# A change to a kernel

A Trainium2 kernel in raw Bass. Each change is traced through the code before it is run; then its result is given, and at the end why.

## The inputs

From the reference program:

~~~python
D_MODEL = 1024
BATCH = 1
SEQ = 256
DEPTH = 2
CHUNK = 64
HEAD_DIM = 64
ROT_DIM = HEAD_DIM // 4
ROPE_THETA = 500000.0
N_HEADS_A = 6
N_HEADS_B = 5
N_HEADS_C = 5
WIDTH_A = N_HEADS_A * HEAD_DIM
WIDTH_B = N_HEADS_B * HEAD_DIM
WIDTH_C = N_HEADS_C * HEAD_DIM
MIX_WIDTH = WIDTH_A + WIDTH_B + WIDTH_C
IDX_HEADS = 8
IDX_DIM = 64
TOPK_MAX = 256
PREV_CHUNKS = 8
BAND = (PREV_CHUNKS + 1) * CHUNK
REL_CLIP = 128
Q_BLOCK = 128
N_BRANCH = 3
FFN_HIDDEN = -(-8 * D_MODEL // (3 * 256)) * 256
RMS_EPS = 1e-6
FORGET_BIAS_LO = 2.0
FORGET_BIAS_HI = 6.0
SPLIT_SIZES = (WIDTH_A, WIDTH_A, WIDTH_A, IDX_HEADS * IDX_DIM, IDX_DIM, IDX_HEADS,
               3 * WIDTH_B, 3 * WIDTH_C, N_HEADS_C, N_BRANCH * D_MODEL)
IN_WIDTH = sum(SPLIT_SIZES)
N_MIXERS = 2
MOBA_HEADS = 16
MOBA_BLOCK = 256
MOBA_TOPK = 3
MOBA_Q_CHUNK = 32
DIL_GROUPS = ((128, 1), (512, 4), (2048, 16))
DIL_HEADS_PER_GROUP = 4
DIL_HEADS = DIL_HEADS_PER_GROUP * len(DIL_GROUPS)
DIL_BLOCK = 128
def setup_inputs(seed=0):
    out = dict(first_inputs(seed))
    for name, value in second_inputs(seed + 1).items():
        if name != "x":
            out[name + "_2"] = value
    return out
def setup_inputs(seed=0):
    import zlib
    import numpy as np
    out = dict(_drawn_inputs(seed))
    spreads = {}
    factors = {'ada_b': 3.32, 'norm1_g': 3.155}
    for name, (base, spread) in spreads.items():
        noise = np.random.default_rng([zlib.crc32(name.encode()), seed]).standard_normal(out[name].shape)
        drawn = base * np.exp(spread * noise) if base else spread * noise
        out[name] = __import__('jax').numpy.asarray(drawn.astype(out[name].dtype))
    for name, factor in factors.items():
        out[name] = (out[name] * factor).astype(out[name].dtype)
    return out
~~~

## The kernel

This version passes the check below. Parts that the changes do not touch are left out, as marked.

~~~python
from contextlib import ExitStack
import numpy as np
import concourse.bass as bass
from concourse import mybir
F32 = mybir.dt.float32
F32R = mybir.dt.float32r
I32 = mybir.dt.int32
ALU = mybir.AluOpType
ACT = mybir.ActivationFunctionType
AX_X = mybir.AxisListType.X
P = 128
S = 256
NT = S // P
D = 1024
KT = D // P
CW = 512
DEPTH = 2
DH = 64
CHUNK = 64
HA, HB, HC, HI = 6, 5, 5, 8
FFN = 2816
DFF = 4096
REL = 128
MOBA_H, DIL_H = 16, 12
DIL = ((128, 1), (512, 4), (2048, 16))
TOPK = S // 4
ALPHA = (2.0 * DEPTH) ** 0.25
RMS_EPS, LN_EPS = 1e-6, 1e-5
SCALE = DH ** -0.5
NEG = -1e30
IDX_OUT = -1e38
PICKED = -3e38
QA, KA, VA = 0, HA * DH, 2 * HA * DH
QI = 3 * HA * DH
KI = QI + HI * DH
WI = KI + DH
QB = WI + HI
QC = QB + HB * DH
KB, KC = QB + 2 * HB * DH, QB + 3 * HB * DH
VB, VC = QB + 4 * HB * DH, QB + 5 * HB * DH
FC = VC + HC * DH
GATE = FC + HC
PROJ_W = GATE + 1
IN_W = GATE + 3 * D
N_PROJ = -(-PROJ_W // CW)
N_GATE = 3 * D // CW
PROJ_SRC = (0, QB, QB + 5 * DH, QB + 10 * DH, QB + 15 * DH, QB + 20 * DH, QB + 25 * DH, FC, PROJ_W)
PROJ_DST = (0, QB, KB, VB, QC, KC, VC, FC)
def proj_pieces(j):
    out = []
    for a, b, d in zip(PROJ_SRC, PROJ_SRC[1:], PROJ_DST):
        lo, hi = max(a, j * CW), min(b, (j + 1) * CW)
        if lo >= hi:
            continue
        d += lo - a
        if out and out[-1][1] + out[-1][2] == d:
            out[-1][2] += hi - lo
        else:
            out.append([lo - j * CW, d, hi - lo])
    return out
NR = 5
# ... lines 62 to 68 stand in the diff
SPLIT = 4
def constants():
    p = np.arange(P)[:, None]
    k = np.arange(S)[None, :]
    d = P + p - k
    parts = [("ident", np.eye(P)), ("ones", np.ones((P, P))), ("eps", np.tile(np.array([[RMS_EPS, LN_EPS]]), (P, 1)))]
    rot = DH // 4
    inv = np.float32(500000.0) ** (-np.arange(0, rot, 2, dtype=np.float32) / np.float32(rot))
    parts.append(("inv", np.tile(inv.astype(np.float32)[None], (P, 1))))
    parts += [("causal", np.where(d >= 0, 0.0, NEG))]
    parts += [("band", np.where(k // CHUNK <= (P + p) // CHUNK, 0.0, NEG))]
    parts.append(("tri", np.where(P + p <= np.arange(3 * P)[None, :], 1 / SCALE, 0.0)))
    inv2 = (1.0 / (np.float32(10000.0) ** (np.arange(0, DH, 2, dtype=np.float32) / np.float32(DH)))).astype(np.float32)
    for t in range(NT):
        ang = ((t * P + p).astype(np.float32) * inv2[None]).astype(np.float32).astype(np.float64)
        parts.append((f"cc{t}", np.concatenate([np.cos(ang), np.cos(ang)], 1)))
        parts.append((f"ss{t}", np.concatenate([-np.sin(ang), np.sin(ang)], 1)))
    for g, (window, dil) in enumerate(DIL):
        parts.append((f"dil{g}", np.where((d >= 0) & (d <= window) & (d % dil == 0), 0.0, NEG)))
    at, cols = {}, 0
    for name, a in parts:
        at[name] = (cols, cols + a.shape[1])
        cols += a.shape[1]
    return np.concatenate([a for _, a in parts], 1).astype(np.float32), at
class Signal:
    def __init__(self, sem, name, book):
        self.sem, self.name, self.known, self.new = sem, name, book[0], book[1]
        self.count = 0
    def mark(self, event):
        self.count += 1
        self.new[self.name, event] = self.count
        return 1
    def at(self, event):
        return self.known[self.name, event] if self.known else 1
def plan():
    chunks, stream = [], []
    count = {"w": 0, "ada": 0, "vec": 0}
    pair = [0]
    def chunk(key, src, row0, ktiles, col0, ncols, steps=None):
        c = dict(key=key, kind="gemm", pair=pair[0] % 2, ncols=ncols, units=[])
        pair[0] += 1
        for k0 in range(0, ktiles, UNIT_K):
            n = min(UNIT_K, ktiles - k0)
            u = dict(kind="w", index=count["w"], n=n, ncols=ncols, src=(src, row0 + k0 * P, n, col0, ncols))
            u["tiles"] = [[(k0 + i, i)] for i in range(n)] if steps is None else steps[k0 // UNIT_K]
            count["w"] += 1
            c["units"].append(u)
        chunks.append(c)
        return c
    def vec(name, src, col0, ncols=CW):
        v = dict(kind="vec", index=count["vec"], name=name, src=(src, col0, ncols), ncols=ncols)
        count["vec"] += 1
        return v
    def ada(l, c):
        units = []
        for i in range(KT // UNIT_K):
            units.append(dict(kind="ada", index=count["ada"], l=l, c=c, i=i))
            count["ada"] += 1
        return dict(key=("ada", l, c), kind="ada", units=units, bank=FIRST_BANK.get((l, c), c % 2))
    def norm1_g(l, half):
        return vec(("norm1_g", l, half), ("norm1_g", l), half * CW)
    def ada_vecs(l, c):
        vs = [vec(("ada_b", l, c), ("ada_b", l), c * CW)]
        if c in (2, 3):
            vs.append(norm1_g(l, c - 2))
        if c in (8, 9):
            vs.append(vec(("norm2_g", l, c - 8), ("norm2_g", l), (c - 8) * CW))
        return vs
    def put(c, vec_args=None):
        stream.extend(c["units"][:-1])
        if vec_args:
            stream.append(vec(*vec_args))
        stream.append(c["units"][-1])
    def phase(parts, adas, summed=True, lead=0, tail=0):
        units = [(l, c, n) for l, c in adas for n in range(KT // UNIT_K)]
        made = {}
        total = sum(-(-args[3] // UNIT_K) for _, args in parts) - lead - tail
        seen = sent = 0
        for vec_args, args in parts:
            done = []
            c = chunk(*args)
            for n, u in enumerate(c["units"]):
                if vec_args and n == len(c["units"]) - 1:
                    stream.append(vec(*vec_args))
                stream.append(u)
                seen += 1
                while sent * total < (seen - lead) * len(units) and sent < len(units):
                    l, a, i = units[sent]
                    if i == 0:
                        made[l, a] = ada(l, a)
                    last_ = i == KT // UNIT_K - 1
                    if last_ and summed:
                        stream.extend(ada_vecs(l, a))
                    stream.append(made[l, a]["units"][i])
                    if last_:
                        done.append(made[l, a])
                    sent += 1
            if summed:
                chunks.extend(done)
        return list(made.values())
    scale0, shift0, scale1, shift1 = first = [ada(0, c) for c in (2, 0, 3, 1)]
    chunks.extend(first)
    stream.extend(scale0["units"] + [norm1_g(0, 0)] + shift0["units"])
    for l in range(DEPTH):
        parts = []
        for j in range(N_PROJ):
            n = min(CW, PROJ_W - j * CW)
            parts.append(((("b_in", l, j), ("b_in", l), j * CW, n), (("proj", l, j), ("w_in", l), 0, KT, j * CW, n)))
        if l == 0:
            (vec0, args0), (vec1, args1) = parts[:2]
            c0, c1 = chunk(*args0), chunk(*args1)
            stream.extend(c0["units"][0:2] + scale1["units"] + [norm1_g(0, 1)] + c1["units"][0:1] + shift1["units"][0:2])
            stream.extend(c1["units"][1:2] + shift1["units"][2:4])
            for c, v in ((c0, vec0), (c1, vec1)):
# ... lines 183 to 193 stand in the diff
                                  ("A", 0, 3, [[[(0, 0)], [(1, 1)]], [[(2, 0)]]])):
                put(chunk(("branch", l, cc, b), ("w_branch", l), k0 * P, kn, cc * CW, CW, steps=st))
        for cc in range(D // CW):
            put(chunk(("wout", l, cc), ("w_out", l), 0, KT, cc * CW, CW))
            if cc == 0:
                for a in late:
                    stream.extend(ada_vecs(*a["key"][1:]))
                chunks.extend(late)
        parts = []
        for j in range(-(-FFN // CW)):
            n = min(CW, FFN - j * CW)
            parts.append((None, (("ffg", l, j), ("w_ffn_in", l), 0, KT, j * CW, n)))
            parts.append((None, (("ffu", l, j), ("w_ffn_in", l), 0, KT, FFN + j * CW, n)))
        if l + 1 < DEPTH:
            parts.append((None, (("ffo", l, 0), ("w_ffn_out", l), 0, FFN // P, 0, CW)))
            phase(parts, [(l, 10), (l, 11)] + [(l + 1, c) for c in range(6)], lead=SPLIT, tail=3)
        else:
            phase(parts, [(l, 10), (l, 11)], lead=SPLIT, tail=8)
        for cc in range(1 if l + 1 < DEPTH else 0, D // CW):
            put(chunk(("ffo", l, cc), ("w_ffn_out", l), 0, FFN // P, cc * CW, CW))
    stream.extend(vec(("final_g", h), ("final_g",), h * CW) for h in range(2))
    for i in range(2):
        heads = (MOBA_H, DIL_H)[i]
        w = 3 * heads * DH
        for j in range(-(-w // CW)):
            n = min(CW, w - j * CW)
            put(chunk(("qkv", i, j), (("moba_w_qkv", "dil_w_qkv")[i],), 0, KT, j * CW, n))
        for cc in range(2):
            put(chunk(("wo", i, cc), (("moba_w_o", "dil_w_o")[i],), 0, heads * DH // P, cc * CW, CW))
        stream.extend(vec((v, i, h), (v, i), h * CW) for h in range(2) for v in ("ln_mix_g", "ln_mix_b"))
        for j in range(DFF // CW):
            put(chunk(("mi", i, j), ("mlp_w_in", i), 0, KT, j * CW, CW))
        for cc in range(2):
            put(chunk(("mo", i, cc), ("mlp_w_out", i), 0, DFF // P, cc * CW, CW))
        stream.extend(vec((v, i, h), (v, i), h * CW) for h in range(2) for v in ("ln_mlp_g", "ln_mlp_b"))
    for n, v in enumerate(v for v in stream if v["kind"] == "vec"):
        v["index"] = n
    for kind in ("ada", "w"):
        for n, u in enumerate(u for u in stream if u["kind"] == kind):
            u["index"] = n
    last = {}
    for c in chunks:
        place = c["pair"] if c["kind"] == "gemm" else ("ada", c["bank"])
        c["before"] = last.get(place)
        last[place] = c["key"]
    return chunks, stream
def heads_one():
    out = [dict(kind="I", h=h, q=QI + h * DH, k=KI) for h in range(HI)]
    out += [dict(kind="B", h=h, q=QB + h * DH, k=KB + h * DH, v=VB + h * DH, o=(HA + h) * DH) for h in range(HB)]
    out += [dict(kind="C", h=h, q=QC + h * DH, k=KC + h * DH, v=VC + h * DH, o=(HA + HB + h) * DH) for h in range(HC)]
    out += [dict(kind="A", h=h, q=QA + h * DH, k=KA + h * DH, v=VA + h * DH, o=h * DH) for h in range(HA)]
    return out
def heads_two(i):
    n = (MOBA_H, DIL_H)[i]
    kind = "MD"[i]
    return [dict(kind=kind, h=h, q=h * DH, k=(n + h) * DH, v=(2 * n + h) * DH, o=h * DH) for h in range(n)]
def build(nc, dram, out, cat, book):
    with ExitStack() as ctx:
        program(nc, ctx, dram, out, cat, book)
def program(nc, ctx, dram, out, cat, book):
    chunks, stream = plan()
    by_key = {c["key"]: c for c in chunks}
    vec_of = {i["name"]: i for i in stream if i["kind"] == "vec"}
# ... lines 257 to 261 left out
    ada_ring = [i for i in ring if i["kind"] == "ada"]
    first_homes = ("rows",) * NPR + ("gates",) * NG + ("upper",) * NU
    def home_of(u):
        n = ada_ring.index(u)
        return first_homes[n] if n < len(first_homes) else ADA_HOME[u["l"]][u["c"]]
    for home, size in (("gates", NG), ("masks", NC), ("mod", 1), ("rows", NPR), ("upper", NU)):
# ... lines 268 to 304 left out
        t, at = place(name, shape, at=free_at[0])
# ... lines 306 to 330 left out
    RB, _ = place("rel_rows", [DEPTH * HB, 2 * REL + 1], at=cm_at)
    RE, _ = place("rel_extended", [DEPTH * HB, 3 * P], at=cm_at + 2048)
    assert max(top) <= nc.sbuf_usable_end, (max(top), nc.sbuf_usable_end)
    scratch = nc.dram_tensor("rel_scratch", [DEPTH * HB, 3 * P], F32)
# ... lines 335 to 364 left out
    ada_in = {"gates": [sem(f"ada_in{i}") for i in range(NG)], "masks": [sem(f"ada_in_2_{i}") for i in range(NC)],
              "rows": [sem(f"ada_in_3_{i}") for i in range(NPR)], "upper": [sem(f"ada_in_4_{i}") for i in range(NU)],
              "mod": [sem("ada_in_5")]}
# ... lines 368 to 379 left out
    drained = signal("drained")
# ... lines 381 to 398 left out
    pool_chain = signal("pool_chain")
# ... lines 400 to 407 left out
    def ada_raw(u):
        if u["home"] == "mod":
            return MOD[:, 10 * CW:12 * CW].rearrange("p (k n) -> p k n", k=UNIT_K)
        return {"gates": ADA_G, "masks": ADA_M, "rows": ADA_P, "upper": ADA_U}[u["home"]][:, u["slot"], :, :]
    def ada_done_by(u):
        return ada_pooled if u["home"] == "mod" else ada_used
# ... lines 414 to 418 left out
    def freed_by(vec):
        what, *ix = vec["name"]
        if what == "norm1_g" and ix[0] == 0:
            return gained, ix[1]
        if what in ("norm1_g", "norm2_g"):
            return drained, ("ada", ix[0], ix[1] + (2 if what == "norm1_g" else 8))
        if what in ("ada_b", "b_in", "b_gate"):
            return drained, ({"ada_b": "ada", "b_in": "proj", "b_gate": "gate"}[what], *ix)
        return vec_used, vec["name"]
    block = ctx.enter_context(nc.Block())
    @block.sync
    def _(sp):
        sp.dma_start(COND, dram["c"].rearrange("b (p k) -> (b p) k", p=P)).then_inc(c_in, 16)
        sp.dma_start(CON[:, 0:n_early], dram["constants"][:, 0:n_early]).then_inc(const_in, 16)
        for item in stream:
            if item["kind"] == "vec":
                n = item["index"]
                if n >= NV:
                    signal_, event = freed_by(vectors[n - NV])
                    sp.wait_ge(signal_.sem, signal_.at(event))
                (name, *ix), col0, ncols = item["src"]
                a = dram[name]
                row = (a[ix[0]:ix[0] + 1, :] if ix else a.rearrange("(a n) -> a n", a=1))[:, col0:col0 + ncols]
                sp.dma_start(VEC[:, n % NV, 0:ncols], row.to_broadcast([P, ncols])).then_inc(vec_in[n % NV], 16)
                continue
            old = item["evicts"]
            if old is not None and old["kind"] == "w":
                sp.wait_ge(lo_ready.sem, lo_ready.at((old["index"], old["n"] - 1)))
            elif old is not None:
                sp.wait_ge(ada_done_by(old).sem, ada_done_by(old).at(old["index"]))
            if item["kind"] == "ada":
                l, c, i = item["l"], item["c"], item["i"]
                if (l, c, i) == (1, 6, 0):
                    sp.wait_ge(drained.sem, drained.at(("ffo", 0, 1)))
                if (l, c, i) in ((0, 10, 0), (1, 10, 0)):
                    sp.wait_ge(headed.sem, headed.at((l, len(heads_one()) - 1)))
                if (l, c, i) == (0, 4, 0):
                    sp.dma_start(CON[:, n_early:n_const], dram["constants"][:, n_early:n_const]).then_inc(late_const_in, 16)
                if (l, c, i) == (0, 0, 0):
                    sp.dma_start(X[:, :, :], dram["x"][0].rearrange("(t p) d -> p t d", p=P)).then_inc(x_in, 16)
                src = dram["ada_w"][l].rearrange("(p k) n -> p k n", p=P)[:, i * UNIT_K:(i + 1) * UNIT_K, c * CW:(c + 1) * CW]
                sp.dma_start(ada_raw(item), src).then_inc(ada_in[item["home"]][item["slot"]], 16)
            else:
                src, row0, n, col0, ncols = item["src"]
                a = tile_rows(src)[row0:row0 + n * P, col0:col0 + ncols].rearrange("(k p) n -> p k n", p=P)
                key = item["index"]
                if key == dil_at:
                    sp.wait_ge(masked.sem, masked.at((DEPTH - 1, HI + HB + HC - 1)))
                    a0, b0 = cat["dil0"][0], cat["dil2"][1]
                    sp.dma_start(DILM[:, :, :], dram["constants"][:, a0:b0].rearrange("p (g k) -> p g k", g=3)).then_inc(dil_in, 16)
                sp.dma_start(RAW[:, item["slot"], 0:n, 0:ncols], a).then_inc(raw_in[item["slot"]], 16)
        for t in range(NT):
            if t == 0:
                sp.wait_ge(rows.sem, rows.at(("h", ("end2", 1), 0, 1)))
            else:
                sp.wait_ge(vec_used.sem, vec_used.at(("ln_mlp_b", 1, 1)))
            sp.dma_start(out[0, t * P:(t + 1) * P, :], X[:, t, :]).then_inc(out_in, 16)
        sp.wait_ge(out_in, 16 * NT)
    @block.gpsimd
    def _(pool):
        def gain_rows(half):
            pool.wait_ge(x_in, 16)
            g = vec_ready(pool, ("norm1_g", 0, half))
            cols = slice(half * CW, (half + 1) * CW)
# ... lines 483 to 489 stand in the diff
            total = MOD[:, u["c"] * CW:(u["c"] + 1) * CW]
            for k in range(UNIT_K):
                kt = u["i"] * UNIT_K + k
                part = ada_raw(u)[:, k, :]
                ins = pool.tensor_scalar(part if kt else total, part, COND[:, kt:kt + 1], None, ALU.mult)
                if kt:
                    ins.then_inc(pool_chain.sem, pool_chain.mark(("scaled", u["c"], kt)))
                    pool.wait_ge(pool_chain.sem, pool_chain.at(("scaled", u["c"], kt)))
                    ins = pool.tensor_tensor(total, total, part, ALU.add)
                if k < UNIT_K - 1:
                    ins.then_inc(pool_chain.sem, pool_chain.mark(("added", u["c"], kt)))
                    pool.wait_ge(pool_chain.sem, pool_chain.at(("added", u["c"], kt)))
            ins.then_inc(ada_pooled.sem, ada_pooled.mark(u["index"]))
            pool.wait_ge(ada_pooled.sem, ada_pooled.at(u["index"]))
        pool.memset(FIRST[32:64, CW:2 * CW], 0.0).then_inc(cleared.sem, cleared.mark("shift"))
        pool.memset(FIRST[32:64, 2 * CW:4 * CW], 1.0 / 32).then_inc(cleared.sem, cleared.mark("ones"))
        pool.wait_ge(cleared.sem, cleared.at("ones"))
        gain_rows(0)
        pool.wait_ge(rows.sem, rows.at("cond"))
        for u in (i for i in ring if i["kind"] == "w"):
            s, n, w = u["index"] % NH, u["n"], u["ncols"]
            if u["index"] == 2:
                gain_rows(1)
            pool.wait_ge(hi_ready.sem, hi_ready.at(u["index"]))
# ... lines 514 to 520 stand in the diff
        todo = [c for c in chunks]
        def pair_free(c):
            what, i, *half = c["before"]
            if half == [1] and what in ("wo", "mo") or c["before"] == ("ffo", 1, 1):
                pe.wait_ge(vec_used.sem, vec_used.at(("final_g", 1) if what == "ffo" else ({"wo": "ln_mix_b", "mo": "ln_mlp_b"}[what], i, 1)))
                return
            if c["before"][0] == "mi":
                pe.wait_ge(act_side.sem, act_side.at(("relu", *c["before"][1:])))
            else:
                pe.wait_ge(drained.sem, drained.at(c["before"]))
        def unit(c, i, A, tiles=range(NT), between=None):
            u = c["units"][i]
            if i == 0 and tiles[0] == 0 and c["before"] is not None:
                pair_free(c)
            s, w = u["index"] % NH, u["ncols"]
            nt = [(a, b) for tile in u["tiles"] for a, b in tile]
            for t in tiles:
                for m, (a, b) in enumerate(nt):
                    if m and between:
                        between()
                    if t == tiles[0]:
                        pe.wait_ge(lo_ready.sem, lo_ready.at((u["index"], b)))
                    xs = A[:, a, :, t * P:(t + 1) * P]
                    passes = ((0, HI_), (0, LO), (1, HI_))
                    for q, (part, W) in enumerate(passes):
                        ins = pe.matmul(BANK[2 * c["pair"] + t][:, 0:w], xs[:, part, :], W[:, s, b, 0:w],
                                        start=(i == 0 and m == 0 and q == 0),
                                        stop=(i == len(c["units"]) - 1 and m == len(nt) - 1 and q == 2))
            if tiles[-1] == NT - 1:
                ins.then_inc(unit_used.sem, unit_used.mark(u["index"]))
            elif i == len(c["units"]) - 1:
                ins.then_inc(product.sem, product.mark(("first tile", c["key"])))
        def ending(A, following=None):
            c = todo.pop(0)
            n = len(c["units"])
            for i in range(n - SPLIT):
                unit(c, i, A)
            for t in range(NT):
                for i in range(max(0, n - SPLIT), n):
                    last = following is not None and (t, i) == (NT - 1, n - 1)
                    unit(c, i, A, (t,), (lambda: turn_tile(*following[:2], 0, following[2])) if last else None)
            if following is not None:
                turn_tile(*following[:2], 1, following[2])
        def turn_tile(tag, src, n, ready):
            t, half = n // 2, n % 2
            if n >= 2:
                pe.wait_ge(turned_lo.sem, turned_lo.at((tag, "tile", n - 2)))
            signal_, event = ready(t, half)
            pe.wait_ge(signal_.sem, signal_.at(event))
            for j in range(4):
                ins = pe.transpose(BANK[(TQ, TP)[n % 2]][:, j * P:(j + 1) * P],
                                   src[:, t, (4 * half + j) * P:(4 * half + j + 1) * P], con("ident"))
            ins.then_inc(turned.sem, turned.mark((tag, "tile", n)))
        def beginning(tag, src, ready, A):
            c = todo.pop(0)
            assert len(c["units"]) == SPLIT
            for i in range(SPLIT):
                pe.wait_ge(turned_lo.sem, turned_lo.at((tag, "tile", i // 2)))
                unit(c, i, A, (0,))
                if i >= 2:
                    turn_tile(tag, src, i, ready)
            for i in range(SPLIT):
                pe.wait_ge(turned_lo.sem, turned_lo.at((tag, "tile", 2 + i // 2)))
# ... lines 584 to 589 left out
            pe.wait_ge(by.sem, by.at(c["units"][-1]["index"]))
            pe.matmul(BANK[SB_[c["bank"]]][:, :], con("ones"), MOD[:, n * CW:(n + 1) * CW],
                      start=True, stop=True).then_inc(product.sem, product.mark(c["key"]))
        def gemms(A, n=None, until=None):
            while todo and (todo[0]["key"][0] in until or todo[0]["kind"] == "ada"):
                c = todo.pop(0)
                if c["kind"] == "ada":
# ... lines 597 to 602 left out
            if n >= 2:
                pe.wait_ge(turned_lo.sem, turned_lo.at((tag, groups[n - 2])))
            signal_, event = ready(g)
            pe.wait_ge(signal_.sem, signal_.at(event))
            for t in range(NT):
                for j in range(min(2, ntiles - 2 * g)):
                    ins = pe.transpose(BANK[(TQ, TP)[n % 2]][:, (j * NT + t) * P:(j * NT + t + 1) * P],
                                       src[:, t, (2 * g + j) * P:(2 * g + j + 1) * P], con("ident"))
            ins.then_inc(turned.sem, turned.mark((tag, g)))
        def sums():
            while todo and todo[0]["kind"] == "ada":
                ada_sum(todo.pop(0))
        def turn_and_start(tag, src, ready, A, ntiles=KT, turned_before=0, between=None):
            n_groups = -(-ntiles // 2)
            c = todo.pop(0)
            for n in range(n_groups + 1):
                if between and n == 2:
                    ada_sum(between)
                if turned_before <= n < n_groups:
                    turn(tag, src, range(n_groups), n, ready, ntiles)
                if n:
                    pe.wait_ge(turned_lo.sem, turned_lo.at((tag, n - 1)))
                    unit(c, n - 1, A)
        def wide(tag, n, name, following):
            c = todo.pop(0)
            last = n - 1
            width = (FFN - last * CW if name == "ffo" else CW) // P
            for i in range(len(c["units"])):
                if i == 2 * last - 2:
                    turn_ffn(pe, turned, turned_lo, rows, drained, tag, last, width, BANK, TQ, TP, O, con)
                pe.wait_ge(turned_lo.sem, turned_lo.at((tag, i // 2, 1)))
                unit(c, i, AT)
            sums()
            ending(AT, following)
        def attention(tag, heads, src, weave, pipe):
            real = lambda h: 0 <= h < len(heads) and heads[h]["kind"] != "I"
            n_tp = len(pipe["tp"])
            def weigh_head(h):
                if real(h):
                    bank = BANK[pipe["tp"][h % n_tp]]
                    copied = p_turned_act if pipe["act_copies"] and h % 2 else p_turned
                    pe.wait_ge(copied.sem, copied.at((tag, h)))
                    v = heads[h]["v"]
                    pt = pipe["pt"][:, h % pipe["n_pt"], :]
                    pe.matmul(bank[:, 384:448], pt[:, 0:P], src[:, 0, v:v + DH], start=True, stop=True)
                    pe.matmul(bank[:, 448:512], pt[:, P:2 * P], src[:, 0, v:v + DH], start=True, stop=False)
                    pe.matmul(bank[:, 448:512], pt[:, 2 * P:3 * P], src[:, 1, v:v + DH], start=False, stop=True)\
                        .then_inc(headed.sem, headed.mark((tag, h)))
            def turn_head(h):
                if real(h):
                    pe.wait_ge(exped.sem, exped.at((tag, h)))
                    if real(h - n_tp):
                        pe.wait_ge(head_out.sem, head_out.at((tag, h - n_tp)))
                    bank = BANK[pipe["tp"][h % n_tp]]
                    for at, cols in ((0, slice(S, S + P)), (P, slice(0, P)), (2 * P, slice(P, S))):
                        ins = pe.transpose(bank[:, at:at + P], SM[:, h % N_SM, cols], con("ident"))
                    ins.then_inc(p_in_psum.sem, p_in_psum.mark((tag, h)))
            for k in range(len(heads) + pipe["weigh"]):
                h = k - pipe["score"]
                if 0 <= h < len(heads) and h % 2 == 0:
                    pe.wait_ge(qk_turned.sem, qk_turned.at((tag, h // 2)))
                    last = h + 1 - 2 * len(pipe["sb"])
                    if last >= 0:
# ... lines 666 to 672 stand in the diff
                        rows_ = slice(n * DH, (n + 1) * DH)
                        pe.matmul(score_bank(pipe, h + n)[:, 0:S], pipe["qk"][rows_, slot, P:S], kk[rows_, :], start=True, stop=True)
                    for n in range(2):
                        rows_ = slice(n * DH, (n + 1) * DH)
                        pe.matmul(score_bank(pipe, h + n)[:, S:S + P], pipe["qk"][rows_, slot, 0:P], kk[rows_, 0:P], start=True, stop=True)\
                            .then_inc(scored.sem, scored.mark((tag, h + n)))
                if k < len(heads) and k % 2 == 0:
                    one, two = heads[k], heads[k + 1]
                    assert one["kind"] == "I" or two["k"] - one["k"] == two["q"] - one["q"] == DH
                    if k >= 2:
                        pe.wait_ge(qk_turned.sem, qk_turned.at((tag, k // 2 - 1)))
                    with_k = one["kind"] != "I" or one["h"] == 0
                    if one["kind"] == "I" and one["h"] == 0:
                        pe.wait_ge(act_side.sem, act_side.at(("keys", tag)))
                    for what, at in (("q", 0), ("k", S))[:2 if with_k else 1]:
                        for t in range(NT):
                            cols = KEY2[:, t, :] if one[what] == two[what] else src[:, t, one[what]:one[what] + 2 * DH]
                            ins = pe.transpose(BANK[TQ][:, at + t * P:at + (t + 1) * P], cols, con("ident"))
                    ins.then_inc(qk_in_psum.sem, qk_in_psum.mark((tag, k // 2)))
                if pipe["turn"] == pipe["weigh"]:
                    turn_head(k - pipe["turn"])
                    weave(k)
                    weigh_head(k - pipe["weigh"])
                else:
                    weigh_head(k - pipe["weigh"])
                    weave(k)
                    turn_head(k - pipe["turn"])
        def x_rows(i):
            def ready(t, half):
                if t == 0:
                    return rows, ("h", "final" if i == 0 else ("end2", 0), 0, half)
                return vec_used, ("final_g", half) if i == 0 else ("ln_mlp_b", 0, half)
            return ready
        pe.wait_ge(const_in, 16)
        def shift_sum(half, bank):
            for j in range(4):
                ins = pe.matmul(bank[:, 4 * half + j:4 * half + j + 1], MOD[:, half * CW + j * P:half * CW + (j + 1) * P], con("ones")[:, 0:1],
                                start=half == 1 and j == 0, stop=j == 3)
            ins.then_inc(product.sem, product.mark(("ada", 0, half)))
        scale0, shift0, scale1, shift1 = (todo.pop(0) for _ in range(4))
        pe.wait_ge(cleared.sem, cleared.at("ones"))
        pe.wait_ge(rows.sem, rows.at("cleared"))
        pe.wait_ge(first_bias_in, 16)
        pe.matmul(BANK[0][:, :], con("ones")[0:64, :], FIRST[0:64, 2 * CW:3 * CW], start=True, stop=False)
        for j in range(4):
            pe.matmul(BANK[1][:, j:j + 1], FIRST[0:1, j * P:(j + 1) * P], con("ones")[0:1, 0:1], start=j == 0, stop=False)
        pe.wait_ge(ada_used.sem, ada_used.at(scale0["units"][-1]["index"]))
        pe.matmul(BANK[0][:, :], con("ones"), MOD[:, 2 * CW:3 * CW], start=False, stop=True)\
            .then_inc(product.sem, product.mark(scale0["key"]))
        for l in range(DEPTH):
            n1_rows = lambda t, half: (rows, ("h", ("n1", 1), t, half))
            n2_rows = lambda t, half, l=l: (rows, ("h", ("n2", l), t, half))
            if l == 0:
                tag = ("n1", l)
                c0, c1 = todo.pop(0), todo.pop(0)
                ready = lambda g: (rows, ("h", ("n1", 0), g // 2))
                turn(tag, O, range(4), 0, ready)
                turn(tag, O, range(4), 1, ready)
                pe.wait_ge(ada_used.sem, ada_used.at(shift0["units"][-1]["index"]))
                shift_sum(0, BANK[1])
                for i in (0, 1):
                    pe.wait_ge(turned_lo.sem, turned_lo.at((tag, i)))
                    unit(c0, i, HT)
# ... lines 736 to 740 left out
                pe.wait_ge(ada_used.sem, ada_used.at(shift1["units"][-1]["index"]))
# ... lines 742 to 750 left out
            pe.wait_ge(drained.sem, drained.at(("proj", l, N_PROJ - 1)))
            def weave(k, l=l):
                if 3 <= k < 3 + HC + 1:
                    forget_products(l, k - 3)
                if k >= GATE_STEP and todo[0]["key"][0:2] == ("gate", l):
# ... lines 756 to 793 left out
            ready = lambda g: (drained, ("branch", l, g // 2, "A"))
# ... lines 795 to 803 left out
            for j in range(n_ff):
                if j < n_ff:
                    for what in ("ffg", "ffu"):
# ... lines 807 to 812 left out
                        if what == "ffg" and j:
                            turn_ffn(pe, turned, turned_lo, rows, drained, ("a", l), j - 1, min(CW, FFN - (j - 1) * CW) // P, BANK, TQ, TP, O, con)
            wide(("a", l), n_ff, "ffo", (("n1", 1), O, n1_rows) if l + 1 < DEPTH else (("x", 0), X, x_rows(0)))
        for i in range(2):
# ... lines 817 to 819 left out
            pe.wait_ge(drained.sem, drained.at(("qkv", i, -(-3 * len(heads) * DH // CW) - 1)))
# ... lines 821 to 826 left out
            for j in range(DFF // CW):
                if j:
# ... lines 829 to 831 left out
                    turn_ffn(pe, turned, turned_lo, rows, drained, ("a2", i), j - 1, CW // P, BANK, TQ, TP, O, con)
# ... lines 833 to 835 left out
    def product_ready(e, key):
        c = by_key[key]
        if c["kind"] == "ada":
# ... lines 839 to 842 left out
    def pair_banks(key):
        return [BANK[2 * by_key[key]["pair"] + t] for t in range(NT)]
    def tile_ready(e, key, t):
# ... lines 846 to 849 left out
        return BANK[2 * by_key[key]["pair"] + t]
    @block.scalar
    def _(act):
# ... lines 853 to 860 left out
                    act.wait_ge(unit_used.sem, unit_used.at(u["index"] - NH))
                act.activation(HI_[:, s, 0:n, 0:w], RAW[:, u["slot"], 0:n, 0:w], ACT.Copy)\
                    .then_inc(hi_ready.sem, hi_ready.mark(u["index"]))
# ... lines 864 to 906 left out
        def across_norm(key, tag, rms, next_tag):
            m = min(SPLIT, len(by_key[key]["units"]))
# ... lines 909 to 985 left out
        for l in range(DEPTH):
# ... lines 987 to 993 left out
            for j in range(N_PROJ):
# ... lines 995 to 1003 left out
                if (l, j) == (1, 0):
                    act.wait_ge(ada_used.sem, ada_used.at(by_key["ada", 1, 5]["units"][-1]["index"]))
                    bias_rows(1)
            first = by_key[("gate", l, 0)]["units"][0]["index"]
            def gate_tanh(j, l=l):
                act.wait_ge(drained.sem, drained.at(("gate", l, j)))
                act.activation(GATES[:, :, j * CW:(j + 1) * CW], GATES[:, :, j * CW:(j + 1) * CW], ACT.Tanh, scale=0.5)\
                    .then_inc(act_side.sem, act_side.mark(("gate", l, j)))
# ... lines 1012 to 1022 left out
            prep_chunk(("gate", l, N_GATE - 1))
# ... lines 1024 to 1033 left out
            squares(("n2", l), 0, (drained, ("wout", l, 0)))
            across_norm(("wout", l, 1), ("n2", l), True, ("n2", l))
            n_ff = -(-FFN // CW)
            for j in range(n_ff):
# ... lines 1038 to 1040 left out
                for t in range(NT):
                    if j >= 2:
                        act.wait_ge(drained.sem, drained.at(("ffu", l, j - 2)))
# ... lines 1044 to 1048 left out
            first = by_key[("ffo", l, 0)]["units"][0]["index"]
            prep(first + 2 * n_ff - 4 + NH)
            turn_hi_ffn(("a", l), n_ff - 1, (FFN - (n_ff - 1) * CW) // P)
            following = ("n1", l + 1) if l + 1 < DEPTH else "final"
            prep_chunk(("ffo", l, 0))
            squares(following, 0, (drained, ("ffo", l, 0)), banks=pair_banks(("ffo", l, 0)) if l + 1 == DEPTH else None)
            across_norm(("ffo", l, 1), following, True, following if l + 1 < DEPTH else ("x", 0))
        for i in range(2):
# ... lines 1057 to 1077 left out
            first = by_key[("mo", i, 0)]["units"][0]["index"]
# ... lines 1079 to 1083 left out
    def _(dve):
# ... lines 1085 to 1099 left out
        ada_units = [(n, i) for n, i in enumerate(ring) if i["kind"] == "ada" and i["home"] != "mod"]
        ada_done = [0]
        ada_pending = []
        ada_order = [c["key"] for c in chunks if c["kind"] == "ada"]
        ada_drained = []
        def may_begin(l, c):
            bank = by_key["ada", l, c]["bank"]
            earlier = [key for key in ada_order[:ada_order.index(("ada", l, c))] if by_key[key]["bank"] == bank]
            return not earlier or earlier[-1] in ada_drained
        def ada_upto(n):
            while ada_done[0] < len(ada_units) and ada_units[ada_done[0]][0] < n:
# ... lines 1111 to 1118 left out
                partial = BANK[SB_[by_key["ada", u["l"], u["c"]]["bank"]]][:, :]
                for k in range(UNIT_K):
                    kt = u["i"] * UNIT_K + k
                    if kt == 0 and (u["l"], u["c"]) in ((0, 3), (0, 1)):
                        dve.wait_ge(cleared.sem, cleared.at("ones"))
                        dve.wait_ge(first_bias_in, 16)
                        link(v.scalar_tensor_tensor(partial, raw[:, k, :], COND[:, kt:kt + 1], FIRST[:, cols], ALU.mult, ALU.add))
                        continue
                    if kt == 0:
                        link(v.tensor_scalar(partial, raw[:, k, :], COND[:, kt:kt + 1], None, ALU.mult))
                        continue
                    total = MOD[:, cols] if kt == KT - 1 else partial
                    ins = v.scalar_tensor_tensor(total, raw[:, k, :], COND[:, kt:kt + 1], partial, ALU.mult, ALU.add)
# ... lines 1132 to 1134 left out
        def ada_drain(key):
# ... lines 1136 to 1141 left out
            if name is None:
                tell(v.tensor_tensor(MOD[:, cols], bank[:, :], b, ALU.add), drained, key)
# ... lines 1144 to 1146 left out
            tell(v.scalar_tensor_tensor(MOD[:, cols], bank[:, :], 1.0, g, ALU.add, ALU.mult), drained, key)
# ... lines 1148 to 1153 left out
        def after(key):
            i = order.index(key) + 1
            while i < len(order) and order[i][0] == "ada":
# ... lines 1157 to 1178 left out
        def scaled(half, coef, tiles=range(NT), to=None):
# ... lines 1180 to 1189 left out
        def first_rows(half):
            cols = slice(half * CW, (half + 1) * CW)
            scale = ("ada", 0, 2 + half)
# ... lines 1193 to 1198 left out
        def first_shift(half):
            shift = ("ada", 0, half)
# ... lines 1201 to 1227 left out
        def across_rms(key, gain, factor, tag, coef, shift, next_tag):
# ... lines 1229 to 1235 left out
            def norm(t):
                first, second = pair_banks((*key[:2], 0))[t], pair_banks(key)[t]
                if coef is not None:
                    ins = v.tensor_tensor(second[:, :], X[:, t, CW:2 * CW], MOD[:, coef + CW:coef + 2 * CW], ALU.mult)
                    if t:
                        tell(ins, drained, key)
# ... lines 1242 to 1264 left out
        def attention(tag, heads, mask_of, weave, pipe, outputs, late=None):
# ... lines 1266 to 1276 left out
            for k in range(len(heads) + pipe["weigh"]):
# ... lines 1278 to 1302 left out
                if pipe["turn"] == pipe["weigh"]:
                    copy_turned(k - pipe["turn"])
                    late(k)
# ... lines 1306 to 1326 left out
        def tables():
            dve.wait_ge(rel_in, 16)
            link(v.tensor_copy(RE[:, 0:S], RB[:, 1:S + 1]))
            say(v.tensor_copy(RE[:, S:3 * P], RB[:, 2 * REL:2 * REL + 1].to_broadcast([DEPTH * HB, P])), "rel")
# ... lines 1331 to 1358 left out
        for l in range(DEPTH):
# ... lines 1360 to 1391 left out
            for j in range(N_PROJ):
# ... lines 1393 to 1400 left out
                tell(ins, drained, key)
# ... lines 1402 to 1430 left out
            first = by_key[("gate", l, 0)]["units"][0]["index"]
# ... lines 1432 to 1447 left out
            def late(k, l=l):
                u = k - GATE_STEP
                if u > 0 and u % 4 == 0:
                    key = ("gate", l, u // 4 - 1)
# ... lines 1452 to 1455 left out
                    tell(v.tensor_tensor(GATES[:, 1, j * CW:(j + 1) * CW], banks[1][:, :], b, ALU.add), drained, key)
# ... lines 1457 to 1466 left out
            attention(l, heads_one(), mask_of, weave, ONE, scaled_output(l), late)
            def branch_out(cc, b):
# ... lines 1469 to 1472 left out
                dve.wait_ge(act_side.sem, act_side.at(("gate", l, j)))
# ... lines 1474 to 1476 left out
                if b == "C":
                    tell(ins, drained, key)
# ... lines 1479 to 1482 left out
                tell(ins, drained, key)
# ... lines 1484 to 1495 left out
            def add_to_x(key, gain, factor, coef):
# ... lines 1497 to 1505 left out
                tell(ins, drained, key)
                after(key)
                if coef is not None:
                    scaled(cc, coef, to=banks)
# ... lines 1510 to 1512 left out
            for j in range(n_ff):
# ... lines 1514 to 1520 left out
                tell(ins, drained, kg)
# ... lines 1522 to 1528 left out
                tell(ins, drained, ku)
                after(ku)
            turn_lo_ffn(("a", l), n_ff - 1, (FFN - (n_ff - 1) * CW) // P)
            more = l + 1 < DEPTH
# ... lines 1533 to 1537 left out
        def residual(key):
# ... lines 1539 to 1544 left out
            tell(ins, drained, key)
# ... lines 1546 to 1572 left out
        for i in range(2):
# ... lines 1574 to 1576 left out
            for j in range(-(-w // CW)):
# ... lines 1578 to 1596 left out
                tell(ins, drained, key)
# ... lines 1598 to 1646 left out
def turn_ffn(pe, turned, turned_lo, rows, drained, tag, j, n, BANK, TQ, TP, O, con):
    signal_, event = (drained, ("ffu", tag[1], j)) if tag[0] == "a" else (rows, (*tag, j))
# ... lines 1649 to 1681 left out
~~~

## The check

Each version is built for the chip and then run in the instruction-level simulator with its race detector on. The run must end, and the outputs must be finite and agree with the reference within bounds. A version can fail by a data race, a semaphore race, a deadlock, NaN or inf, wrong values, a read of memory that it has not written, or a refusal by the build. The simulator fills memory that was never written with NaN and refuses most reads of bytes that still belong to an earlier tile.

## Change 1, to the kernel above

~~~diff
--- before.py
+++ after.py
@@ -62,7 +62,7 @@
 NG, NC = 6, 3
 NPR, NU = 7, 3
 FIRST_BANK = {(0, 2): 0, (0, 0): 1, (0, 3): 0, (0, 1): 1}
-ADA_HOME = (("gates",) * 8 + ("mod",) * 2 + ("masks",) * 2, ("masks",) * 6 + ("gates",) * 4 + ("masks",) * 2)
+ADA_HOME = (("gates",) * 8 + ("mod",) * 2 + ("masks",) * 2, ("masks",) * 6 + ("gates",) * 2 + ("mod",) * 2 + ("masks",) * 2)
 NH = 5
 NV = 5
 UNIT_K = 2
@@ -183,11 +183,11 @@
                 stream.extend((c["units"][2], vec(*v), c["units"][3]))
             phase(parts[2:], [(l, c) for c in (4, 5, 6, 7)])
         else:
-            phase(parts, [(l, c) for c in (6, 7, 8, 9)], lead=6)
+            phase(parts, [(l, c) for c in (6, 7)], lead=6)
         parts = []
         for j in range(N_GATE):
             parts.append(((("b_gate", l, j), ("b_in", l), GATE + j * CW), (("gate", l, j), ("w_in", l), 0, KT, GATE + j * CW, CW)))
-        late = phase(parts, [(l, 8), (l, 9)] if l == 0 else [], summed=False)
+        late = phase(parts, [(l, 8), (l, 9)], summed=False)
         for cc in range(D // CW):
             for b, k0, kn, st in (("C", 5, 3, [[[(8, 0)], [(6, 1)]], [[(7, 0)]]]),
                                   ("B", 3, 3, [[[(3, 0)], [(4, 1)]], [[(5, 0)]]]),
@@ -483,7 +483,7 @@
             for t in range(NT):
                 ins = pool.tensor_tensor(O[:, t, cols], X[:, t, cols], g, ALU.mult)
             ins.then_inc(gained.sem, gained.mark(half))
-        first_gate = by_key["gate", 0, 0]["units"][0]["index"]
+        first_gates = [by_key["gate", l, 0]["units"][0]["index"] for l in range(DEPTH)]
         pooled = [i for i in ada_ring if i["home"] == "mod"]
         def modulation_sum(u):
             pool.wait_ge(ada_in["mod"][0], 16 * (u["turn"] + 1))
@@ -514,7 +514,7 @@
             for b in range(n):
                 pool.tensor_tensor(LO[:, s, b, 0:w], RAW[:, u["slot"], b, 0:w], HI_[:, s, b, 0:w].bitcast(F32),
                                    ALU.subtract).then_inc(lo_ready.sem, lo_ready.mark((u["index"], b)))
-            if u["index"] >= first_gate - 2 and (u["index"] - first_gate + 2) % 3 == 0 and pooled:
+            if pooled and (since := u["index"] - first_gates[pooled[0]["l"]] + 2) >= 0 and since % 3 == 0:
                 modulation_sum(pooled.pop(0))
     @block.tensor
     def _(pe):
@@ -666,7 +666,7 @@
                         by = exped if heads[last]["kind"] == "I" else masked
                         pe.wait_ge(by.sem, by.at((tag, last)))
                     if h == 0 and heads[0]["kind"] == "I":
-                        pe.wait_ge(drained.sem, drained.at(("ada", tag, (7, 9)[tag])))
+                        pe.wait_ge(drained.sem, drained.at(("ada", tag, 7)))
                     slot = h // 2 % pipe["n_qk"]
                     kk = KIT[:, :] if heads[h]["kind"] == "I" else pipe["qk"][:, slot, S:2 * S]
                     for n in range(2):
~~~

### Trace

1. The diff, hunk by hunk.
 - `ADA_HOME[1]`: chunks 8 and 9 of layer 1 move from "gates" (`ADA_G`, 6 slots) to "mod" (one slot, `MOD[:, 10*CW:12*CW]`).
 - `plan`: the layer 1 proj phase carries adas 6 and 7; 8 and 9 go to the gate phase with `summed=False`, as `late`.
 - Pool: `first_gate` becomes `first_gates`, one per layer.
 - Pool: the trigger for `modulation_sum` uses the layer of `pooled[0]`.
 - PE: the first score waits for `drained` of ("ada", tag, 7), where layer 1 used 9.

2. Does the layer 1 DMA into `MOD[:, 10*CW:12*CW]` overwrite layer 0's chunks 10 and 11 while they are needed? SP waits at `(l, c, i) == (1, 6, 0)` for `drained.at(("ffo", 0, 1))`. Chunk 6 precedes chunk 8 in the stream, and SP issues in order. The printed part of `across_rms` tells `drained` at t=1 on a write that uses the finished `X` and overwrites `second`, so the gated sum has already been formed. The gain arithmetic itself is left out. The printed order closes this.

3. Slot turnover: the mod ring now has 16 entries, 8 per layer. (1,8,0) evicts (0,9,3), and `ada_done_by` gives `ada_pooled`. Its turn is 8, so Pool waits for 16*9 = 144 on `ada_in["mod"][0]`; the last turn, 15, waits for 256. Each DMA follows the pooling of the previous one, so only one is in flight on that semaphore. The Trainium skill's DMA page warns about two in flight sharing one semaphore; that does not occur here.

4. Pool triggers: the first eight entries have l=0 and fire at since 0, 3, ..., 21, as before. After eight pops, `pooled[0]["l"]` is 1 and the count restarts at `first_gates[1]`. Once the list is empty, `if pooled` guards the subscript.

5. Can Pool block its own feed in layer 1? Call the first gate unit g. There are 24 gate units and 8 ada units; `sent * 24 < seen * 8` sends them at seen 1, 4, 7, ..., 22. The first DMA follows unit g, and Pool waits for it after unit g-2. The second follows g+3, awaited after g+1. The last follows g+21, awaited after g+19. SP is therefore two weight units ahead at each wait. The RAW slot count is left out, but these offsets equal layer 0's.

6. Do vector slots close a cycle? With lead 6, total is 26; the last unit of ada 6 is sent at seen 16, and that of ada 7 at seen 29. The order becomes ada_b6, b_in4, b_in5, b_in6, ada_b7, b_in7, then b_gate0 to 5. With NV=5, b_gate0 waits for proj 4, b_gate3 for ada 7, b_gate4 for proj 7. All need only units already split. b_gate5 waits for gate 0, but stands before unit g+23, after the last awaited DMA. No cycle appears. The late vectors after wout 0 start with ada_b8, which waits for gate 1, already possible then.

7. PE and banks: ada 7 finishes sending at proj unit 29, so it is appended after proj 7 and `gemms` takes it. Ada 6 uses bank index 0 and ada 7 index 1; DVE drains in chunk order, so the wait on 7 covers both score banks. Waiting still for 9 would have been circular, since 9 is now summed after wout 0; the edited wait avoids that.

8. Pool's `total` at MOD chunks 8 and 9: could layer 0's readers remain? Pool waits for a DMA issued after ffo 0 drained, later than layer 0's n2 scaling. Pool also writes `part` only in the 10/11 area. All operands are SBUF, legal for GpSimd, with semaphores through `pool_chain` and `ada_pooled`.

9. Layer 1's own chunks 10 and 11: DVE writes that MOD area in the FFN phase. Beforehand it drains ada 9 after wout 0, which needs PE's product, which waits on `by` (its choice is left out; layer 0's mod chunks need `ada_pooled` there). `may_begin` also requires ada 8 and 9 drained by bank. `after(key)` precedes `scaled(cc, coef, ...)`, so scale 8/9 is ready in time.

10. DVE's `ada_units` skip "mod" by home, so layer 1 needs no extra list. The riskiest new access is the DMA over MOD chunks 10 and 11, closed by the SP wait on ("ffo", 0, 1). Unseen layer-specific scheduling is the remaining doubt. The forecast is a pass.

Verdict before the run: it passes the check (chance of passing: 84 in 100).

### Result

The version deadlocked.

~~~text
DeadlockException: Deadlock detected!
simulate(): machine quiescent with 33 timeline(s) still parked — deadlock:
  core 0 I-11714: parked on SemWait { wait: SyncWait { sync_type: semaphore, id: 101, ant_name: Some("raw_in1"), wait_mode: sem_ge_imm, wait_value: Some(128), wait_reg: None }, receive_overhead_ns: 4 }
  core 0 I-14195: parked on SemWait { wait: SyncWait { sync_type: semaphore, id: 147, ant_name: Some("unit_used"), wait_mode: sem_ge_imm, wait_value: Some(32), wait_reg: None }, receive_overhead_ns: 7 }
  core 0 I-1477: parked on SemWait { wait: SyncWait { sync_type: semaphore, id: 171, ant_name: Some("pool_chain"), wait_mode: sem_ge_imm, wait_value: Some(23), wait_reg: None }, receive_overhead_ns: 35 }
  core 0 I-233: parked on SemWait { wait: SyncWait { sync_type: semaphore, id: 149, ant_name: Some("ada_pooled"), wait_mode: sem_ge_imm, wait_value: Some(1), wait_reg: None }, receive_overhead_ns: 0 }
  core 0 I-3440: parked on SemWait { wait: SyncWait { sync_type: semaphore, id: 146, ant_name: Some("lo_ready"), wait_mode: sem_ge_imm, wait_value: Some(63), wait_reg: None }, receive_overhead_ns: 29 }
[cut]
~~~

## Trying a fix

Pool is parked on "pool_chain" for 23, and another timeline on "ada_pooled" for 1, so no unit has been pooled; the list is cut. `modulation_sum` marks two events for a chunk's first unit ("added" 0, "scaled" 1) and three for each of the other three: 11 a chunk, 22 for layer 0's chunks 8 and 9. The keys `("scaled", u["c"], kt)` and `("added", u["c"], kt)` name no layer. The new `ADA_HOME` row pools layer 1's chunks 8 and 9 too, so `mark` overwrites layer 0's entry, and `at(("added", 8, 0))` returns 23 already in layer 0's first sum. Pool stops there, and the splits behind it stop. A repair can make the keys distinct by layer, at both marks and both waits; `ada_pooled` is keyed by the unit's index and is sound.

~~~diff
--- before.py
+++ after.py
@@ -494,10 +494,10 @@
                 ins = pool.tensor_scalar(part if kt else total, part, COND[:, kt:kt + 1], None, ALU.mult)
                 if kt:
-                    ins.then_inc(pool_chain.sem, pool_chain.mark(("scaled", u["c"], kt)))
-                    pool.wait_ge(pool_chain.sem, pool_chain.at(("scaled", u["c"], kt)))
+                    ins.then_inc(pool_chain.sem, pool_chain.mark(("scaled", u["l"], u["c"], kt)))
+                    pool.wait_ge(pool_chain.sem, pool_chain.at(("scaled", u["l"], u["c"], kt)))
                     ins = pool.tensor_tensor(total, total, part, ALU.add)
                 if k < UNIT_K - 1:
-                    ins.then_inc(pool_chain.sem, pool_chain.mark(("added", u["c"], kt)))
-                    pool.wait_ge(pool_chain.sem, pool_chain.at(("added", u["c"], kt)))
+                    ins.then_inc(pool_chain.sem, pool_chain.mark(("added", u["l"], u["c"], kt)))
+                    pool.wait_ge(pool_chain.sem, pool_chain.at(("added", u["l"], u["c"], kt)))
             ins.then_inc(ada_pooled.sem, ada_pooled.mark(u["index"]))
             pool.wait_ge(ada_pooled.sem, ada_pooled.at(u["index"]))
~~~

With the layer in the key, each wait asks for the count of the increment just before it, 1 to 22 in layer 0 and 23 to 44 in layer 1, so Pool no longer waits on itself. No memory or instruction is added. The remaining risk is a second fault hidden so far: the layer 1 feed of the one "mod" slot, or a left-out line that assumes the old homes. The printed order supports both, so a pass is likely. Chance of passing: 84 in 100.

The patched version passed the check.

The run confirms that the repeated keys caused the deadlock and that the program, as simulated, passes with the layer in them; the patched version was not run on a chip. The patch cures the fault and gives up neither an overlap nor any part of the change. The "scaled" and "added" keys were mended together, so neither edit is proven alone. No other printed place shows the same slip.

## Why change 1 failed

The rule comes from the kernel's own `Signal`: `mark` stores `self.new[self.name, event] = self.count` and `at` reads that entry back, so a repeated event keeps only its last count. Where that last mark stands behind a wait on the event on the same engine, as here, the wait can never be met. Before the change only layer 0's chunks had home "mod", so each key was marked once. A chip would hang too (not run).

The trace in hindsight. Step 8 went wrong. It closed the chain with "with semaphores through `pool_chain` and `ada_pooled`", without reading the keys. `ada_pooled` marks `u["index"]`, which is unique; the `pool_chain` keys are not once chunks 8 and 9 of both layers are pooled. `Signal.mark` and the loop body of `modulation_sum` were both printed, and gave marks 1 and 23 for one key before any run.

Step 3 counted sixteen pooled units, but step 4 checked only the trigger, not what each unit records. Step 5 asked whether Pool could block its own feed and looked only at the DMA offsets. Those offsets recount correctly, as do the totals in steps 3 and 6, but Pool stops inside its first sum, in layer 0. Step 10 put "the remaining doubt" in unseen scheduling, which was false, since the deciding lines were printed. The patched version passed with the slot, the triggers and the SP wait as the change had them.

To carry over. When a change runs a block for a second layer, check that every event key it marks still differs between the layers, by the layer itself or by something else unique such as `u["index"]`. This kernel's `Signal` keeps only the last count for a repeated key, so a wait that stands before that last mark on the same engine becomes unreachable.
